# A change to a kernel

A Trainium2 kernel in raw Bass. Each change is traced through the code before it is run; then its result is given, and at the end why.

## The inputs

From the reference program:

~~~python
D_MODEL = 2048
BATCH = 1
SEQ = 256
DEPTH = 4
N_MIXERS = 4
N_SSD = (DEPTH + 3) // 4
N_FOX = (DEPTH + 2) // 4
N_MLA = (DEPTH + 1) // 4
N_S5 = DEPTH // 4
ALPHA = (2.0 * DEPTH) ** 0.25
BETA = (8.0 * DEPTH) ** -0.25
LN_EPS = 1e-5
RMS_EPS = 1e-6
Q_BLOCK = 128
SSD_EXPAND = 2
SSD_D_INNER = SSD_EXPAND * D_MODEL
SSD_HEADDIM = 64
SSD_HEADS = SSD_D_INNER // SSD_HEADDIM
SSD_GROUPS = 8
SSD_STATE = 128
SSD_CONV = 4
SSD_CHUNK = 128
SSD_CONV_DIM = SSD_D_INNER + 2 * SSD_GROUPS * SSD_STATE
SSD_IN_DIM = SSD_D_INNER + SSD_CONV_DIM + SSD_HEADS
DT_PROJ_SCALE = 0.1
FOX_HEADS = 16
FOX_HEAD_DIM = D_MODEL // FOX_HEADS
FOX_WIDTH = FOX_HEADS * FOX_HEAD_DIM
FOX_IN_DIM = 4 * FOX_WIDTH + FOX_HEADS
FGATE_PROJ_SCALE = 0.1
MLA_HEADS = 16
MLA_Q_RANK = 512
MLA_KV_RANK = 512
MLA_NOPE = 128
MLA_ROPE = 64
MLA_V = 128
MLA_WIDTH = MLA_HEADS * MLA_V
MLA_IN_DIM = MLA_Q_RANK + MLA_KV_RANK + MLA_ROPE + MLA_WIDTH
ROPE_BASE = 10000.0
S5_WIDTH = D_MODEL
S5_GROUP = 16
def setup_inputs(seed=0):
    out = dict(first_inputs(seed))
    for name, value in second_inputs(seed + 1).items():
        if name != "x":
            out[name + "_2"] = value
    return out
def setup_inputs(seed=0):
    import zlib
    import numpy as np
    out = dict(_drawn_inputs(seed))
    spreads = {}
    factors = {'ssd_conv_b': 5.59,
     'ssd_norm_w': 8.0,
     'mla_q_norm': 8.0,
     'mla_kv_norm': 8.0,
     's5_lambda_re': 64.0,
     's5_lambda_im': 64.0,
     's5_log_step': 64.0,
     's5_b_re': 64.0,
     's5_b_im': 64.0,
     's5_c_re': 64.0,
     's5_c_im': 64.0,
     's5_d': 6.666,
     's5_w_glu': 2.892,
     's5_b_glu': 8.0,
     'g_mix_2': 3.149,
     'diff_lambda_2': 4.531,
     'diff_subln_2': 5.566,
     'g_cross_2': 8.0,
     'g_mem_2': 8.0,
     'g_ffn_2': 4.094,
     'conv_b_2': 28.654,
     'g_final_2': 7.703}
    for name, (base, spread) in spreads.items():
        noise = np.random.default_rng([zlib.crc32(name.encode()), seed]).standard_normal(out[name].shape)
        drawn = base * np.exp(spread * noise) if base else spread * noise
        out[name] = jnp.asarray(drawn.astype(out[name].dtype))
    for name, factor in factors.items():
        out[name] = (out[name] * factor).astype(out[name].dtype)
    return out
~~~

## The kernel

This version passes the check below. Parts that the changes do not touch are left out, as marked.

~~~python
from contextlib import ExitStack
import numpy as np
import concourse.bass as bass
from concourse import mybir
F32 = mybir.dt.float32
F32R = mybir.dt.float32r
I32 = mybir.dt.int32
ACT = mybir.ActivationFunctionType
ALU = mybir.AluOpType
AX = mybir.AxisListType
P = 128
T = 256
TT = T // P
D = 2048
# ... lines 15 to 19 left out
LEAD = 3
# ... lines 21 to 29 left out
CHUNKS5 = 16
FOX_SLOT = SSD_GROUPS * 16 + 1
MLA_SLOT = FOX_SLOT + 4 * 20 + 1
S5_SLOT = MLA_SLOT + 9 + 4 * 12
CKV_SLOT = S5_SLOT + 64
MIX_SLOT = CKV_SLOT + 8
# ... lines 36 to 40 left out
    at = [0]
# ... lines 42 to 154 left out
C_ID, C_TRI, C_TRIQ, C_ONES = 0, 128, 256, 384
# ... lines 156 to 160 left out
CONSTS = C_NHALF + 64
# ... lines 162 to 187 left out
def arrays(w):
# ... lines 189 to 192 left out
    con, hot, add = shape_constants()
# ... lines 194 to 225 left out
class At:
    def __init__(self, first, step=0, it=None):
        self.first, self.step, self.it = first, step, it
    def plus(self, k):
        return At(self.first + k, self.step, self.it)
    def over(self, k):
        assert self.step % k == 0
        return At(self.first // k, self.step // k, self.it)
    def times(self, k):
        return At(self.first * k, self.step * k, self.it)
    def value(self):
        return self.first if self.it is None else self.it * self.step + self.first
def wait(engine, sem, at, k=0):
    at = at.plus(k) if isinstance(at, At) else At(at + k)
    if at.it is not None:
        assert at.step + at.first > 0
        engine.wait_ge(sem, at.value())
    elif at.first > 0:
        engine.wait_ge(sem, at.first)
class Claims:
# ... lines 246 to 253 left out
    def claim(self, pair):
        if self.it is None:
            self.used[pair] += 1
            return At(self.used[pair] - 1)
        self.local[pair] += 1
        return At(self.used[pair] - self.start * self.step[pair] + self.local[pair] - 1, self.step[pair], self.it)
# ... lines 260 to 262 left out
def program(nc, a, keep):
    def sb(name, shape, dt=F32, within=keep):
        return within.enter_context(nc.sbuf_tensor(name, shape, dt))
    def sem(name):
        return keep.enter_context(nc.semaphore(name))
    acc = sb("acc", [P, TT, D])
    XH = sb("XH", [P, KC, T], F32R)
    XL = sb("XL", [P, KC, T], F32R)
    with ExitStack() as loads:
        raw = sb("raw", [P, RING, SLOT], F32, loads)
    WL = sb("WL", [P, RING, SLOT], F32R)
# ... lines 274 to 276 left out
    con = sb("con", [P, CONSTS])
# ... lines 278 to 294 left out
    ident = con[:, C_ID:C_ID + P]
    tri = con[:, C_TRI:C_TRI + P]
    triq = con[:, C_TRIQ:C_TRIQ + P]
# ... lines 298 to 330 left out
    with ExitStack() as s:
# ... lines 332 to 371 left out
        with ExitStack() as s2:
            toep = sb("toep", [P, 16, 384], within=s2)
            with ExitStack() as s3:
                rows2 = sb("rows2", [P, D], within=s3)
# ... lines 376 to 381 left out
            cprob = toep_row[:, 0:D].rearrange("p (h q k) -> p h q k", h=MEM_HEADS, q=TT)
            cprobT = toep_row[:, D:2 * D].rearrange("p (h n) -> p h n", h=MEM_HEADS)
# ... lines 384 to 391 left out
    with ExitStack() as s:
# ... lines 393 to 403 left out
        d5 = sb("d5", [P, CHUNKS5], within=s)
# ... lines 405 to 412 left out
        rows5 = con[:, C_TRI:C_MASK].rearrange("p (k j r i) -> p k j r i", k=2, j=4, r=3)
# ... lines 414 to 422 left out
    bank = [banks[:, i, :] for i in range(8)]
# ... lines 424 to 427 left out
    direct_dram = nc.dram_tensor("direct_scratch", [CHUNKS5, P, P], F32, kind="Internal").ap()
# ... lines 429 to 431 left out
    hi_ready = sem("hi_ready")
    lo_ready = sem("lo_ready")
    slots_used = sem("slots_used")
# ... lines 435 to 441 stand in the diff
    xh_ready = sem("xh_ready")
    xl_ready = sem("xl_ready")
# ... lines 444 to 470 left out
    x_silu = sem("x_silu")
    back_done = sem("back_done")
# ... lines 473 to 479 stand in the diff
    decay_ready = sem("decay_ready")
    m_ready = sem("m_ready")
# ... lines 482 to 524 left out
    direct_ready = sem("direct_ready")
    direct_stored = sem("direct_stored")
    rows_ready = sem("rows_ready")
    turns_stored = sem("turns_stored")
    turns_loaded = [sem(f"turns_loaded{i}") for i in range(2)]
    trig_ready = sem("trig_ready")
# ... lines 531 to 537 stand in the diff
    y5h_ready = sem("y5h_ready")
# ... lines 539 to 545 stand in the diff
    gnat_ready = sem("gnat_ready")
    unat2_ready = sem("unat2_ready")
    gT_done = sem("gT_done")
# ... lines 549 to 578 left out
    def slot_width(n):
# ... lines 580 to 582 left out
        r = n.first + n.step - MIX_SLOT
        if not 0 <= r < CROSS_SLOT - MIX_SLOT:
            return SLOT
        return 4 * 384 if r < 8 or (r - 8) % 12 < 8 else 2 * N
    EARLY = {x + LEAD for x in (FOX_SLOT, MLA_SLOT, S5_SLOT, MIX_SLOT, CROSS_SLOT, FFN_SLOT)}
    def split_high(act, n, early=False):
        if n.it is None and (n.first >= SLOTS or (n.first in EARLY and not early)):
            return
        wait(act, raw_loaded[n.first % RING], n.over(RING).times(16), 16)
        wait(act, slots_used, n, 1 - PARTS)
        at = slice(0, slot_width(n))
        nc.scalar.activation(WH[:, n.first % PARTS, at], raw[:, n.first % RING, at], ACT.Copy).then_inc(hi_ready, 1)
    def split_low(dve, n, early=False):
        if n.it is None and (n.first >= SLOTS or (n.first in EARLY and not early)):
            return
        wait(dve, hi_ready, n, 1)
        at = slice(0, slot_width(n))
        nc.vector.tensor_tensor(WL[:, n.first % RING, at], raw[:, n.first % RING, at],
                                WH[:, n.first % PARTS, at].bitcast(F32), ALU.subtract).then_inc(lo_ready, 1)
    def first_lows(pool, slot, r):
        pool.wait_ge(src_ready, 4 * (r - 1) + 2)
        for n in range(slot, slot + (1 if slot == S5_SLOT else 2)):
            low_in_halves(pool, n)
    def low_in_halves(pool, n):
# ... lines 607 to 609 left out
        for lo in (0, half):
            at = slice(lo, lo + half)
# ... lines 612 to 614 left out
    def products(pe, n, chunks, width, pair, first, last, xh=XH, xl=XL, k0=0, cols=None, done=True, only=None,
                 tts=range(TT)):
        wait(pe, lo_ready, n, 1)
        place, low = n.first % PARTS, n.first % RING
        wh = WH[:, place, 0:chunks * width].rearrange("p (k n) -> p k n", k=chunks)
        wl = WL[:, low, 0:chunks * width].rearrange("p (k n) -> p k n", k=chunks)
        lo, hi = cols or (0, width)
        for k in only or range(chunks):
            for tt in tts:
                out = pairs[pair][tt][:, lo:hi]
                at = slice(tt * P, tt * P + P)
                start, stop = first and k == 0, last and k == chunks - 1
                nc.tensor.matmul(out, xh[:, k0 + k, at], wh[:, k, lo:hi], start=start, stop=False)
                nc.tensor.matmul(out, xh[:, k0 + k, at], wl[:, k, lo:hi], start=False, stop=False)
                ins = nc.tensor.matmul(out, xl[:, k0 + k, at], wh[:, k, lo:hi], start=False, stop=stop)
        if done:
            ins.then_inc(slots_used, 1)
        return ins
    def products_across(pe, n, pair, s, ks=range(4)):
# ... lines 634 to 637 left out
        for k in ks:
            for c in range(4):
                out = banks[:, 2 * pair + c // 2, (c % 2) * T:(c % 2) * T + T]
                at = slice(c * P, c * P + P)
# ... lines 642 to 645 left out
        if ks[-1] == 3:
            ins.then_inc(slots_used, 1)
    def out_products_of(pe, claims, n, c, pair, chunks=4, first=0):
        wait(pe, free[pair], claims.claim(pair))
        products(pe, n.plus(c), chunks, N, pair, True, True, YH, YL, k0=first)
    def begin_half(pe, claims, slot, chunks, begun, c, upto):
        if begun[c] == 0 and c % 2 == 0:
            wait(pe, free[c // 2], claims.claim(c // 2))
        half_products(pe, At(slot + c), chunks, bank[c][:, :], 0, range(begun[c], upto))
        begun[c] = upto
    def last_products(pe, claims, slot, i, source, chunks=4, begun=(0, 0, 0, 0), turn_second=None, beside=None):
        for tt in range(TT):
            for c in range(4):
# ... lines 659 to 664 left out
                if c % 2 == 0 and (tt or not begun[c]):
                    wait(pe, free[c // 2], claims.claim(c // 2))
                rest = range(0 if tt else begun[c], chunks)
                half_products(pe, At(slot + c), chunks, bank[c][:, :], tt, rest).then_inc(slots_used if tt else half_done, 1)
                if tt == 1 and c == 2 and i is not None:
                    turn_groups(pe, i, source, 0, 2)
        if i is not None:
            turn_groups(pe, i, source, 2, 4)
    def half_products(pe, n, chunks, out, tt, ks):
# ... lines 674 to 677 left out
        at = slice(tt * P, tt * P + P)
# ... lines 679 to 683 left out
    def first_products(pe, claims, n, width, pair, i, source, ends=True):
        wait(pe, free[pair], claims.claim(pair))
        for s in range(2):
            pe.wait_ge(xl_ready, 8 * i + s + 1)
            products(pe, n.plus(s), 4, width, pair, s == 0, False, k0=4 * s, tts=(0,), done=False)
        turn_groups(pe, i, source, 4, 6)
        for s in range(2):
            pe.wait_ge(xl_ready, 8 * i + 4 + s + 1)
            products(pe, n.plus(s), 4, width, pair, s == 0, False, k0=4 * s, tts=(1,))
            turn_groups(pe, i, source, 6 + s, 7 + s)
        pe.wait_ge(xl_ready, 8 * i + 7)
        products(pe, n.plus(2), 4, width, pair, False, False, k0=8)
# ... lines 696 to 701 stand in the diff
            dve.wait_ge(half_done, half_count[0])
        else:
            dve.wait_ge(slots_used, slot + c + 1)
        at = acc[:, tt, c * N:c * N + N]
        ins = nc.vector.tensor_tensor(at, at, bank[c][:, :], ALU.add)
        if c % 2:
            ins.then_inc(free[c // 2], 1)
# ... lines 709 to 711 left out
    def add_out(dve, n, c, pair):
        wait(dve, slots_used, n, c + 1)
        for tt in range(TT):
            at = acc[:, tt, c * N:c * N + N]
            ins = nc.vector.tensor_tensor(at, at, pairs[pair][tt][:, :], ALU.add)
        ins.then_inc(free[pair], 1)
    def evacuate(act, dst, pair, n, width=N):
        wait(act, slots_used, n, 1)
        for tt in range(TT):
            ins = nc.scalar.activation(dst[:, tt, 0:width], pairs[pair][tt][:, 0:width], ACT.Copy)
        ins.then_inc(free[pair], 1)
# ... lines 723 to 727 left out
    def narrow_products(pe, n, out):
# ... lines 729 to 736 left out
        ins.then_inc(slots_used, 1)
    def keep_busy(pe, out, count):
        for _ in range(count):
            nc.tensor.transpose(out, ident, ident)
    def turn_groups(pe, i, source, lo, hi):
# ... lines 742 to 749 stand in the diff
            for k in range(4):
                ins = nc.tensor.transpose(bank[4 + q % 4][:, k * P:k * P + P],
                                          rows_of(source, tt, slice((c + k) * P, (c + k + 1) * P)), ident)
            ins.then_inc(xt_done, 1)
    def turn_high(act, i, lo=0, hi=8):
        for q in range(lo, hi):
            tt, c = q // 4, 4 * (q % 4)
            if i == 5:
                act.wait_ge(slots_used, CKV_SLOT + 2 * (q % 4) + 2)
            act.wait_ge(xt_done, 8 * i + q + 1)
            nc.scalar.activation(XH[:, c:c + 4, tt * P:tt * P + P],
                                 bank[4 + q % 4][:, :].rearrange("p (k t) -> p k t", k=4), ACT.Copy).then_inc(xh_ready, 1)
    def turn_low(dve, i, lo=0, hi=8):
        for q in range(lo, hi):
            tt, c = q // 4, 4 * (q % 4)
            dve.wait_ge(xh_ready, 8 * i + q + 1)
            at = (slice(None), slice(c, c + 4), slice(tt * P, tt * P + P))
            nc.vector.tensor_tensor(XL[at], bank[4 + q % 4][:, :].rearrange("p (k t) -> p k t", k=4),
                                    XH[at].bitcast(F32), ALU.subtract).then_inc(xl_ready, 1)
    def scale_residual(dve):
        for tt in range(TT):
            nc.vector.tensor_scalar(acc[:, tt, :], acc[:, tt, :], ALPHA, None, ALU.mult)
        dve.drain()
    turn_after = {0: 0, 1: 0, 2: 1, 3: 2, 4: 3, 5: 5, 6: 6, 7: 7}
    HALVES = [(tt, slice(h * D // 2, (h + 1) * D // 2)) for tt in range(TT) for h in range(2)]
    def statistics(dve, source, c):
        dve.drain()
        for tt in range(TT):
            nc.vector.bn_stats(stats[:, tt, c, :], source[:, tt, c * N:c * N + N])
    def last_out(dve, slot, i, norm, begun=False, low_second=None, beside=None):
# ... lines 780 to 790 left out
        if i is not None:
            turn_low(dve, i, 0, 2)
        add_half(dve, slot, 1, 3)
        norm(dve, 1)
        if i is not None:
            turn_low(dve, i, 2, 6)
            dve.wait_ge(lo_ready, slot + 3 + LEAD)
            split_low(dve, At(slot + 3 + LEAD))
            turn_low(dve, i, 6, 7)
            split_low(dve, At(slot + 4 + LEAD), True)
            turn_low(dve, i, 7, 8)
    def last_splits(act, slot, i, begun=False):
# ... lines 803 to 805 left out
        if i is not None:
            turn_high(act, i, 0, 2)
        split_high(act, At(slot + 2 + LEAD))
        if i is not None:
            turn_high(act, i, 2, 4)
        split_high(act, At(slot + 3 + LEAD))
        if i is not None:
            turn_high(act, i, 4, 6)
            split_high(act, At(slot + 4 + LEAD), True)
            turn_high(act, i, 6, 8)
    def aggregate(dve, tt, of=stats):
# ... lines 817 to 837 left out
        def norm(dve, tt, of=stats):
# ... lines 839 to 856 left out
        for tt in range(TT):
# ... lines 858 to 873 left out
    def ssd_tensor(pe, claims):
# ... lines 875 to 888 left out
        def turn_half(g, tt):
            wait(pe, normed, g, 1 + tt)
            for k in range(4):
                ins = nc.tensor.transpose(bank[6 + k // 2][:, (k % 2) * T + tt * P:(k % 2) * T + tt * P + P],
                                          yn[:, tt, k * P:k * P + P], ident)
# ... lines 894 to 903 left out
        def group(g, n, first, last):
            wait(pe, free[1], claims.claim(1))
            for s in range(4):
                products(pe, n.plus(s), 4, N, 1, s == 0, s == 3, k0=4 * s)
# ... lines 908 to 911 left out
            wait(pe, free[0], claims.claim(0))
            products(pe, n.plus(4), 4, N, 0, True, False)
# ... lines 914 to 919 left out
            for k in range(6):
                for tt in range(TT):
                    source = natx[:, tt, k * P:k * P + P] if k < 4 else natbc[:, tt, (k - 4) * P:(k - 3) * P]
                    ins = nc.tensor.transpose(bank[4 + k // 2][:, (k % 2) * T + tt * P:(k % 2) * T + tt * P + P],
                                              source, ident)
            ins.then_inc(turned, 1)
            for s in range(1, 4):
                products(pe, n.plus(4 + s), 4, N, 0, False, s == 3, k0=4 * s)
            wait(pe, x_silu, g, 1)
            for tt in range(TT):
                for k in range(4):
                    nc.tensor.transpose(bank[4 + tt][:, k * P:k * P + P], xc[:, k, tt * P:tt * P + P], ident)
            nc.tensor.transpose(bank[6][:, 0:P], xc[:, 4, 0:P], ident).then_inc(back_done, 1)
# ... lines 933 to 937 left out
            if first:
                wait(pe, free[1], claims.claim(1))
            for c in range(3):
                if first:
                    products(pe, o.plus(c), 4, 256, 1, c == 0, False, k0=4 * c)
# ... lines 943 to 947 left out
            if first:
                products(pe, o.plus(3), 4, 256, 1, False, True, k0=12)
# ... lines 950 to 955 left out
            nc.tensor.matmul(bank[4][:, :], xc[:, 5, P:T], state[:, :], start=True, stop=True).then_inc(yoff_done, 1)
            if not first and not last:
# ... lines 958 to 964 stand in the diff
            group(At(i), At(1 + 16 * i), False, False)
        group(At(SSD_GROUPS - 1), At(1 + 16 * (SSD_GROUPS - 1)), False, True)
        pe.wait_ge(yl_ready, SSD_GROUPS)
        last_products(pe, claims, FOX_SLOT - 4, 1, acc, turn_second=lambda: turn_half(At(SSD_GROUPS - 1), 1))
# ... lines 969 to 1076 left out
    def ssd_vector(dve):
        dve.wait_ge(params_loaded, 16 * 5)
        nc.vector.tensor_scalar(hrow[:, :], hrow[:, :], 0.5, None, ALU.mult)
        def time_steps(n):
            wait(dve, slots_used, n, 1)
# ... lines 1082 to 1176 left out
        def weighted(g, k):
            c, half = k // 2, k % 2
            wait(dve, decay_ready, g.times(4), k + 1)
            nc.vector.tensor_tensor(em[:, c, 4 * half:4 * half + 4, :], decay[:, k % 2, :, :],
                                    cbm[:, c:c + 1, :].to_broadcast([P, 4, P]), ALU.mult).then_inc(m_ready, 1)
        def group(g, n, first, last):
            if g.it is None:
                xs = slice(4 * g.first, 4 * g.first + 4)
                bc = slice(32 + g.first, 48, 8)
# ... lines 1186 to 1236 left out
            dve.drain()
            nc.vector.tensor_tensor(by_head(xdte[:, :]), by_head(xdt[:, 0, :]), wide(heads(ea[:, 0, :], g)),
# ... lines 1239 to 1245 stand in the diff
            o = n.plus(8)
            if first:
# ... lines 1248 to 1332 left out
        for tt in range(TT):
# ... lines 1334 to 1349 left out
        for j, at in enumerate((0, K_AT[kind])):
# ... lines 1351 to 1389 left out
        for tt in range(TT):
            ins = nc.tensor.transpose(bank[7][:, T + tt * P:T + tt * P + P], yh[:, tt, :], ident)
        ins.then_inc(headT_done, 1)
    def head_to_sbuf(act, m, p, pair, n, kind):
        wait(act, slots_used, n, 1)
        wait(act, head_ready, m, -1)
        for tt in range(TT):
            ins = nc.scalar.activation(nat[:, p, tt, 0:WIDTH[kind]], pairs[pair][tt][:, 0:WIDTH[kind]], ACT.Copy)
        ins.then_inc(free[pair], 1)
# ... lines 1399 to 1476 left out
        for tt in range(TT):
# ... lines 1478 to 1495 left out
        for tt in range(TT):
# ... lines 1497 to 1503 left out
    def fox_tensor(pe, claims):
# ... lines 1505 to 1514 left out
        def body(m, n, first):
            o = 0
            for h in range(4):
# ... lines 1518 to 1521 left out
                else:
                    wait(pe, free[pair], claims.claim(pair))
# ... lines 1524 to 1550 left out
    def last_heads_tensor(pe, claims, m, kind, slot, i, source, chunks=4, begun=None):
# ... lines 1552 to 1620 left out
    def fox_vector(dve):
        def forget_gates(n):
            dve.wait_ge(params_loaded, 16 * 6)
            wait(dve, slots_used, n, 1)
# ... lines 1625 to 1687 left out
    def mla_tensor(pe, claims):
        first_products(pe, claims, At(MLA_SLOT), N, 0, 2, acc)
        wait(pe, free[1], claims.claim(1))
# ... lines 1691 to 1694 left out
        wait(pe, free[1], claims.claim(1))
        products(pe, At(z), 4, N, 1, True, False)
        pe.wait_ge(kpe_rows, 1)
        for tt in range(TT):
# ... lines 1699 to 1712 left out
        for tt in range(TT):
# ... lines 1714 to 1718 left out
        def up_queries(n, pair):
            wait(pe, free[pair], claims.claim(pair))
# ... lines 1721 to 1741 left out
        def body(m, n):
# ... lines 1743 to 1747 left out
            wait(pe, free[1], claims.claim(1))
# ... lines 1749 to 1888 left out
    def mla_vector(dve):
# ... lines 1890 to 1896 left out
        for tt in range(TT):
# ... lines 1898 to 1915 left out
        dve.wait_ge(slots_used, MLA_SLOT + 9)
# ... lines 1917 to 2041 left out
    def s5_tensor(pe, claims):
        def across(i, ks=range(4)):
            pair, s = BLOCK5[i]
            if s == 0 and ks[0] == 0:
                wait(pe, free[pair], claims.claim(pair))
            if i >= 32 and ks[0] == 0:
                pe.wait_ge(y5l_ready, s + 1)
            products_across(pe, At(S5_SLOT + i), pair, s, ks)
        def turn_inputs(c):
# ... lines 2051 to 2053 left out
            for x in range(2):
                for j in range(4):
                    ins = nc.tensor.transpose(bank[4 + 2 * x][:, j * P:j * P + P],
                                              bs5[:, x, j, :, :].rearrange("p s i -> p (s i)"), ident)
# ... lines 2058 to 2068 left out
        def direct_of(c):
            pe.wait_ge(csel_ready, c + 1)
            pe.wait_ge(wb_ready, c + 1)
            for x in range(2):
                for j in range(4):
                    ins = nc.tensor.matmul(bank[4][32 * j:32 * j + 32, 0:P], bs5[:, x, j, 0, :],
                                           cs5[:, x, j, 0:4, :].rearrange("p n i -> p (n i)"),
                                           start=x == 0, stop=x == 1)
            ins.then_inc(direct_done, 1)
        def outputs_of(c):
            pe.wait_ge(state_made, c + 1)
            pe.wait_ge(direct_ready, 16 * 4 * (c + 1))
# ... lines 2081 to 2089 left out
        pe.wait_ge(xl_ready, 25)
        keep_busy(pe, bank[4][:, 0:P], 60)
        turn_groups(pe, 3, acc, 4, 6)
        for i in range(4):
            pe.wait_ge(xl_ready, 28 + i + 1)
            across(i)
            if i < 2:
                turn_groups(pe, 3, acc, 6 + i, 7 + i)
        turn_inputs(0)
# ... lines 2099 to 2107 stand in the diff
            outputs_of(c)
            across(i + 1, (2,))
            if c + 1 < CHUNKS5:
# ... lines 2111 to 2114 left out
        def outs(j, i, swap=0):
            pe.wait_ge(o5l_ready, j + 1)
            for c in range(4):
                out_products_of(pe, claims, At(S5_SLOT + i), c, (c + swap) % 2)
        def gate(j, i, pair):
            wait(pe, free[pair], claims.claim(pair))
            for s in range(4):
                products_across(pe, At(S5_SLOT + i + s), pair, s)
# ... lines 2123 to 2129 left out
        for c in range(4):
            out_products_of(pe, claims, At(S5_SLOT + 56), c, c % 2)
            if c == 1:
                pe.wait_ge(rvec_ready, 1)
                turn_groups(pe, 4, memory, 0, 4)
        turn_groups(pe, 4, memory, 4, 8)
# ... lines 2136 to 2138 left out
    def s5_scalar(act):
        n = S5_SLOT
# ... lines 2141 to 2149 left out
        def ring(c):
            nc.scalar.activation(ring5[:, :, 1:64], co5[:, R4, 4 * c:4 * c + 4].unsqueeze(2).to_broadcast([P, 4, 63]),
# ... lines 2152 to 2165 left out
        def rows_of_chunk(c):
            four = slice(4 * c, 4 * c + 4)
# ... lines 2168 to 2185 left out
        def highs(q):
            nc.scalar.activation(XH[:, 4 * q:4 * q + 4, :], uy5[:, 4 * q:4 * q + 4, :], ACT.Copy).then_inc(y5h_ready, 1)
        def keep_z(b):
            act.wait_ge(slots_used, n + 16 + 4 * b + 4)
            pair = b % 2
            nc.scalar.activation(z5[:, 4 * b:4 * b + 4, :].rearrange("p c t -> p (c t)"),
                                 banks[:, 2 * pair:2 * pair + 2, :].rearrange("p b n -> p (b n)"),
                                 ACT.Copy).then_inc(free[pair], 1)
# ... lines 2194 to 2201 left out
        act.wait_ge(slots_used, n + 4)
        stack(0, (0, 1), range(16))
        act.drain().then_inc(u4_ready, 1)
# ... lines 2205 to 2214 stand in the diff
                trig(c + 1)
                ring(c + 1)
            if c == 0:
                stack(0, (2, 3), range(16))
            if c == 1:
                stack(0, (3, 4), range(16)).then_inc(free[0], 1)
            b = c // 2
            if 2 <= c < 8:
                if c % 2 == 0:
                    act.wait_ge(slots_used, n + 4 * b + 4)
                    stack(b, (0, 4), range(8))
                else:
                    stack(b, (0, 4), range(8, 16)).then_inc(free[b % 2], 1)
# ... lines 2228 to 2232 left out
            if c + 1 < CHUNKS5:
# ... lines 2234 to 2243 left out
        highs(3)
# ... lines 2245 to 2249 left out
        def glu(j, pair, last):
            nc.scalar.activation(tz5[:, :, :], z5[:, 4 * j:4 * j + 4, :], ACT.Tanh, scale=0.5).then_inc(ztanh_ready, 1)
            act.wait_ge(slots_used, n + last + 1)
# ... lines 2253 to 2255 left out
            ins.then_inc(free[pair], 1)
            act.drain().then_inc(gtanh5_ready, 1)
        def high_gated(j, last):
            act.wait_ge(o5_ready, j + 1)
            if last:
                act.wait_ge(slots_used, n + last)
# ... lines 2262 to 2279 left out
        turn_high(act, 4, 0, 4)
# ... lines 2281 to 2283 left out
        turn_high(act, 4, 4, 8)
        split_to(66)
    def s5_vector(dve):
        n = S5_SLOT
# ... lines 2288 to 2292 left out
        def select(target, kind, powers, t1, t2, c):
            four = slice(4 * c, 4 * c + 4)
            shape = [P, 4, powers, 32]
            re, im = (pows5[:, x, 0:powers, kind, four].rearrange("p n j -> p j n").unsqueeze(3).to_broadcast(shape)
                      for x in range(2))
            lo, hi = (rows5[:, kind, :, r:r + 2, :].rearrange("p j r i -> p j (r i)").unsqueeze(2).to_broadcast(shape)
# ... lines 2299 to 2304 left out
            for h in range(2):
                at = slice(64 * h, 64 * h + 64)
# ... lines 2307 to 2320 left out
        def scan(c):
            dve.wait_ge(v_done, c + 1)
            dve.wait_ge(trig_ready, c + 1)
# ... lines 2324 to 2331 stand in the diff
            dve.wait_ge(ring_ready, c + 1)
# ... lines 2333 to 2339 stand in the diff
            if c:
                dve.wait_ge(y5_done, c)
            one, two, three, four = (q4[:, i, :].rearrange("p (j k) -> p j k", j=4)[:, :, 0:63] for i in range(4))
            nc.vector.tensor_tensor(x5[:, 0, :, 1:64], one, four, ALU.subtract)
            nc.vector.tensor_tensor(x5[:, 1, :, 1:64], two, three, ALU.add)
            dve.drain().then_inc(state_made, 1)
        def direct(c):
            dve.wait_ge(direct_done, c + 1)
            if c:
                dve.wait_ge(direct_stored, 16 * c)
            nc.vector.scalar_tensor_tensor(dn5[:, 0:32], jump5[:, :], d5[:, c:c + 1], bank[4][:, 0:32], ALU.mult, ALU.add)
            nc.vector.tensor_copy(dn5[:, 32:P], bank[4][:, 32:P])
            dve.drain().then_inc(direct_copied, 1)
        def lows(q):
            dve.wait_ge(y5h_ready, q + 1)
            at = (slice(None), slice(4 * q, 4 * q + 4), slice(None))
            nc.vector.tensor_tensor(XL[at], uy5[at], XH[at].bitcast(F32), ALU.subtract).then_inc(y5l_ready, 1)
# ... lines 2357 to 2363 left out
        for q in range(4):
            at = slice(32 * q, 32 * q + 32)
# ... lines 2366 to 2375 stand in the diff
            split_low(dve, At(n + 8 + 2 * c))
            if c + 1 < CHUNKS5:
                output_tables(c + 1)
        lows(3)
# ... lines 2380 to 2384 left out
        def gate(j):
            dve.wait_ge(ztanh_ready, j + 1)
            nc.vector.scalar_tensor_tensor(tz5[:, :, :], tz5[:, :, :], 1.0, z5[:, 4 * j:4 * j + 4, :], ALU.add, ALU.mult)
# ... lines 2388 to 2394 stand in the diff
            dve.wait_ge(o5h_ready, j + 1)
            nc.vector.tensor_tensor(YL[:, :, :], q5[:, :, :], YH[:, :, :].bitcast(F32), ALU.subtract).then_inc(o5l_ready, 1)
        memory_norm = rms_norm(4, memory, memory)
        def add_outs(j, i, swap=0):
            for c in range(4):
# ... lines 2400 to 2403 left out
                elif c == 2:
                    turn_low(dve, 4, 0, 4)
# ... lines 2406 to 2426 left out
        for c in range(4):
            split_to(60 + c + LEAD)
            if c == 0:
                turn_low(dve, 4, 4, 8)
            add_out(dve, At(slot), c, c % 2)
            statistics(dve, acc, c)
# ... lines 2433 to 2509 left out
    def s5_pool(pool):
# ... lines 2511 to 2521 left out
        def place_direct(c):
# ... lines 2523 to 2528 left out
            for q in range(4):
                pool.dma_start(dt5[32 * q:32 * q + 32, :, 32 * (3 - q):P],
                               direct_dram[c].rearrange("(j i) w -> i j w", j=4)[:, :, 0:32 * (q + 1)]).then_inc(direct_ready, 16)
# ... lines 2532 to 2534 left out
    def memory_tensor(pe, claims):
        for j in range(2):
            wait(pe, free[j], claims.claim(j))
        for s in range(4):
            pe.wait_ge(xl_ready, 36 + s + 1)
            for j in range(2):
                products(pe, At(CKV_SLOT + 2 * s + j), 4, N, j, s == 0, s == 3, k0=4 * s)
        wait(pe, free[1], claims.claim(1))
# ... lines 2543 to 2549 left out
    def memory_scalar(act):
# ... lines 2551 to 2563 left out
        ins.then_inc(free[1], 1)
# ... lines 2565 to 2577 left out
        for tt in range(TT):
# ... lines 2579 to 2586 left out
    def memory_pool(pool):
        rows = a["mem"].rearrange("(t p) d -> p t d", p=P)
        pool.wait_ge(state_made, CHUNKS5)
        for tt in range(TT):
# ... lines 2591 to 2596 left out
        def store_rows(quarters):
            for q in quarters:
                pool.dma_start(rvec_dram[8 * q:8 * q + 8, :, :].rearrange("p h i -> h p i"),
                               rvec[:, :].unsqueeze(1).to_broadcast([MIX_HEADS, 8, N])).then_inc(rvec_stored, 16)
        store_rows((0,))
        pool.wait_ge(slots_used, S5_SLOT + 48)
        store_rows((1,))
        pool.wait_ge(slots_used, S5_SLOT + 50)
# ... lines 2605 to 2607 left out
        pool.wait_ge(slots_used, S5_SLOT + 54)
# ... lines 2609 to 2619 left out
        for i in range(4):
            if i:
                pool.wait_ge(slots_used, CKV_SLOT - 4 + i)
# ... lines 2623 to 2629 left out
        for i in range(5, 8):
            pool.wait_ge(slots_used, CKV_SLOT - 2 + i)
# ... lines 2632 to 2634 left out
    def mix_tensor(pe, claims):
        def body(m, n, kind, before, first):
            for h in range(2):
# ... lines 2638 to 2640 left out
                wait(pe, free[h], claims.claim(h))
# ... lines 2642 to 2738 left out
    def cross_tensor(pe, claims):
# ... lines 2740 to 2780 left out
        first_products(pe, claims, n, N, 0, 6, src, ends=False)
        products(pe, n.plus(3), 4, N, 0, False, True, k0=12, tts=(0,), done=False).then_inc(cq_half, 1)
        products(pe, n.plus(3), 4, N, 0, False, True, k0=12, tts=(1,), done=False, only=(0, 1))
        turn_query(0)
        products(pe, n.plus(3), 4, N, 0, False, True, k0=12, tts=(1,), only=(2, 3))
# ... lines 2786 to 2799 left out
    def cross_scalar(act):
# ... lines 2801 to 2805 left out
        act.wait_ge(slots_used, CROSS_SLOT + 4)
        nc.scalar.activation(nat[:, 0, 1, :], bank[1][:, :], ACT.Copy).then_inc(free[0], 1)
        act.drain().then_inc(cq_nat, 1)
        for tt in range(TT):
# ... lines 2810 to 2823 left out
    def cross_vector(dve):
# ... lines 2825 to 2843 left out
        def scaled(tt):
            dve.wait_ge(cpv_done, tt + 1)
            nc.vector.tensor_tensor(nat[:, 0, tt, :].rearrange("p (h n) -> p h n", n=P),
                                    value_bank(tt).rearrange("p (h n) -> p h n", n=P),
                                    csum[:, :, tt:tt + 1].to_broadcast([P, MEM_HEADS, P]), ALU.mult).then_inc(co_nat, 1)
# ... lines 2849 to 2880 left out
    def ffn_tensor(pe, claims):
# ... lines 2882 to 2897 left out
        def body(i, n, first, last=False):
            if first:
                first_products(pe, claims, n, N, 0, 7, src)
            else:
                wait(pe, free[0], claims.claim(0))
# ... lines 2903 to 2911 left out
            else:
                wait(pe, free[1], claims.claim(1))
# ... lines 2914 to 2917 left out
            if not first:
                for c in range(1, 4):
                    out_products_of(pe, claims, n.plus(4), c, 1 - c % 2)
                wait(pe, free[1], claims.claim(1))
# ... lines 2922 to 2924 left out
            if last:
                products(pe, u.plus(3), 4, N, 1, False, True, k0=12, tts=(0,), done=False).then_inc(up_half, 1)
# ... lines 2927 to 2940 left out
    def ffn_scalar(act):
# ... lines 2942 to 2948 left out
        def body(i, n, first, last=False):
# ... lines 2950 to 2966 left out
            if last:
# ... lines 2968 to 2970 left out
                wait(act, slots_used, u, 4)
                nc.scalar.activation(natu[:, 1, :], bank[3][:, :], ACT.Copy).then_inc(free[1], 1)
# ... lines 2973 to 2984 left out
        nc.scalar.activation(src[:, 1, D // 2:D], src[:, 1, D // 2:D], ACT.Copy, scale=powout[:, 1:2]).then_inc(scaled, 1)
    def ffn_vector(dve):
# ... lines 2987 to 3010 left out
        def last_half():
# ... lines 3012 to 3023 left out
            nc.vector.tensor_scalar(src[:, 1, 0:D // 2], src[:, 1, 0:D // 2], powout[:, 1:2], None,
                                    ALU.mult).then_inc(src_ready, 1)
        def body(i, n, first):
            dve.drain()
            at = i.times(4)
            at = slice(at.first, at.first + 4) if at.it is None else bass.ds(at.value(), 4)
# ... lines 3030 to 3074 left out
            add_half(dve, SLOTS - 4, 0, c)
        rms_norm(9, acc, src)(dve, 0)
        last_half()
# ... lines 3078 to 3085 stand in the diff
                wait(sp, slots_used, n, 1 - RING)
            source = a["stream"][n.first:n.first + 1] if n.it is None else a["stream"][bass.ds(n.value(), 1)]
            sp.dma_start(raw[:, n.first % RING, 0:width],
                         source[:, :, 0:width].rearrange("s p n -> (s p) n")).then_inc(raw_loaded[n.first % RING], 16)
        def load_each(first, after):
            for n in range(first, after):
                load(At(n))
        def load_run(first, period, count):
# ... lines 3094 to 3107 stand in the diff
        sp.wait_ge(src_ready, 34)
        sp.dma_start(a["y"][0:P, :], src[:, 0, :]).then_inc(out_stored, 16)
        sp.wait_ge(src_ready, 35)
        sp.dma_start(a["y"][P:T, 0:D // 2], src[:, 1, 0:D // 2]).then_inc(out_stored, 16)
        sp.wait_ge(scaled, 1)
        sp.dma_start(a["y"][P:T, D // 2:D], src[:, 1, D // 2:D]).then_inc(out_stored, 16)
# ... lines 3114 to 3121 stand in the diff
        pool.dma_start(cw[:, :, :], a["ssd_taps"]).then_inc(params_loaded, 16)
        pool.dma_start(nw[:, :], a["ssd_norm"]).then_inc(params_loaded, 16)
# ... lines 3124 to 3149 left out
        norm_powers(pool, S5_SLOT, 3)
# ... lines 3151 to 3159 left out
        load_norm(pool, 9)
        pool.dma_start(fw[:, :, :], a["ff_taps"]).then_inc(fw_loaded, 16)
# ... lines 3162 to 3173 stand in the diff
        s5_scalar(act)
        memory_scalar(act)
        turn_high(act, 5, 0, 6)
        split_high(act, At(MIX_SLOT + LEAD), True)
        turn_high(act, 5, 6, 8)
        mix_scalar(act)
        cross_scalar(act)
# ... lines 3181 to 3192 stand in the diff
        fox_vector(dve)
        dve.wait_ge(xt_done, 24)
# ... lines 3195 to 3198 left out
        turn_low(dve, 5, 0, 6)
        split_low(dve, At(MIX_SLOT + LEAD), True)
        turn_low(dve, 5, 6, 8)
        mix_vector(dve)
        cross_vector(dve)
        ffn_vector(dve)
# ... lines 3205 to 3211 stand in the diff
        s5_tensor(pe, claims)
        memory_tensor(pe, claims)
# ... lines 3214 to 3216 left out
def kernel(**inputs):
# ... lines 3218 to 3224 left out
    a["y"] = nc.dram_tensor("out_y", (T, D), F32, kind="ExternalOutput").ap()
    build(nc, a)
    result = run_bass_kernel_spmd(nc, [ins], core_ids=[0])
    return result.results[0]["out_y"].reshape(1, T, D)
~~~

## The check

Each version is built for the chip and then run in the instruction-level simulator with its race detector on. The run must end, and the outputs must be finite and agree with the reference within bounds. A version can fail by a data race, a semaphore race, a deadlock, NaN or inf, wrong values, a read of memory that it has not written, or a refusal by the build. The simulator fills memory that was never written with NaN and refuses most reads of bytes that still belong to an earlier tile.

## Change 1, to the kernel above

~~~diff
--- before.py
+++ after.py
@@ -435,7 +435,7 @@
     free = [sem("pair0_free"), sem("pair1_free")]
     params_loaded = sem("params_loaded")
     ident_loaded = sem("ident_loaded")
-    x_loaded = [sem(f"x_loaded{tt}") for tt in range(TT)]
+    x_loaded = [[sem(f"x_loaded{tt}{h}") for h in range(2)] for tt in range(TT)]
     norm_loaded = sem("norm_loaded")
     src_ready = sem("src_ready")
     xt_done = sem("xt_done")
@@ -473,7 +473,6 @@
     bnat_ready = sem("bnat_ready")
     xdt_ready = sem("xdt_ready")
     cb_done = sem("cb_done")
-    cb_ready = sem("cb_ready")
     acs_stored = sem("acs_stored")
     arow_loaded = sem("arow_loaded")
     seg_ready = sem("seg_ready")
@@ -531,7 +530,6 @@
     ring_ready = sem("ring_ready")
     v_done = sem("v_done")
     v_read = sem("v_read")
-    scanned = sem("scanned")
     state_made = sem("state_made")
     y5_done = sem("y5_done")
     y5_read = sem("y5_read")
@@ -539,7 +537,6 @@
     y5l_ready = sem("y5l_ready")
     ztanh_ready = sem("ztanh_ready")
     gtanh5_ready = sem("gtanh5_ready")
-    glu_read = sem("glu_read")
     o5_ready = sem("o5_ready")
     o5h_ready = sem("o5h_ready")
     o5l_ready = sem("o5l_ready")
@@ -696,6 +693,23 @@
         pe.wait_ge(xl_ready, 8 * i + 8)
         if ends:
             products(pe, n.plus(3), 4, width, pair, False, True, k0=12)
+    def opening(pe, claims):
+        pe.wait_ge(ident_loaded, 16)
+        keep_busy(pe, bank[4][:, 0:P], 16)
+        turn_groups(pe, 0, acc, 0, 2)
+        wait(pe, free[0], claims.claim(0))
+        for s in range(2):
+            pe.wait_ge(xl_ready, s + 1)
+            products(pe, At(s), 4, 256, 0, s == 0, False, k0=4 * s, tts=(0,), done=False)
+            turn_groups(pe, 0, acc, 2 + s, 3 + s)
+        turn_groups(pe, 0, acc, 4, 6)
+        for s in range(2):
+            pe.wait_ge(xl_ready, 4 + s + 1)
+            products(pe, At(s), 4, 256, 0, s == 0, False, k0=4 * s, tts=(1,))
+            turn_groups(pe, 0, acc, 6 + s, 7 + s)
+        for s in range(2, 4):
+            pe.wait_ge(xl_ready, 4 + s + 1)
+            products(pe, At(s), 4, 256, 0, False, s == 3, k0=4 * s)
     def add_half(dve, slot, tt, c):
         if tt == 0:
             half_count[0] += 1
@@ -742,8 +756,7 @@
         for q in range(lo, hi):
             tt, c = q // 4, 4 * (q % 4)
             if i == 0:
-                pe.wait_ge(x_loaded[tt], 16)
-                pe.wait_ge(ident_loaded, 16)
+                pe.wait_ge(x_loaded[tt][c // 8], 16)
             else:
                 pe.wait_ge(src_ready, 4 * turn_after[i] + 2 * tt + c // 8 + 1)
             wait(pe, xl_ready, 8 * i + q - 3)
@@ -958,7 +971,7 @@
                 wait(pe, free[0], claims.claim(0))
                 for s in range(4):
                     products(pe, n.plus(12 + s), 4, 256, 0, s == 0, s == 3, k0=4 * s)
-        first_products(pe, claims, At(0), 256, 0, 0, acc)
+        opening(pe, claims)
         narrow_products(pe, At(4), bank[7][:, 0:T])
         group(At(0), At(5), True, False)
         for i in range(1, SSD_GROUPS - 1):
@@ -1239,7 +1252,7 @@
                                     ALU.mult).then_inc(xdt_ready, 1)
             wait(dve, cb_done, g, 1)
             nc.vector.tensor_tensor(cbm[:, :, :], bank[7][:, 0:T].rearrange("p (c t) -> p c t", c=TT),
-                                    triq.unsqueeze(1).to_broadcast([P, TT, P]), ALU.mult).then_inc(cb_ready, 1)
+                                    triq.unsqueeze(1).to_broadcast([P, TT, P]), ALU.mult)
             seg(g, 0)
             split_low(dve, n.plus(7 + LEAD))
             weighted(g, 0)
@@ -2099,9 +2112,11 @@
         for c in range(CHUNKS5):
             i = 4 + 2 * c
             if c == 0:
+                direct_of(c)
                 across(i)
             inputs_of(c)
-            direct_of(c)
+            if c:
+                direct_of(c)
             if c:
                 across(i)
             across(i + 1, (0, 1))
@@ -2205,10 +2220,13 @@
         turned_inputs(0)
         stack(0, (1, 2), range(16))
         for c in range(CHUNKS5):
+            if c == 13:
+                act.wait_ge(slots_used, n + 30)
+                highs(0)
+                highs(1)
             if c == 14:
-                act.wait_ge(slots_used, n + 32)
-                for q in range(3):
-                    highs(q)
+                act.wait_ge(slots_used, n + 31)
+                highs(2)
             split_high(act, At(n + 7 + 2 * c))
             if c + 1 < CHUNKS5:
                 rows_of_chunk(c + 1)
@@ -2324,8 +2342,10 @@
             cos, sin = (trig5[:, x:x + 1, :].to_broadcast([P, 2, T]) for x in range(2))
             v = bank[5].rearrange("p (x t) -> p x t", x=2)
             nc.vector.tensor_tensor(w5[:, 0:2, :], v, cos, ALU.mult)
+            if c:
+                direct(c)
             nc.vector.tensor_tensor(w5[:, 2:4, :], v, sin, ALU.mult).then_inc(v_read, 1)
-            direct(c)
+            dve.drain()
             nc.vector.tensor_tensor(w5[:, 0, :], w5[:, 0, :], w5[:, 3, :], ALU.add)
             nc.vector.tensor_tensor(w5[:, 1, :], w5[:, 1, :], w5[:, 2, :], ALU.subtract)
             dve.drain()
@@ -2333,7 +2353,7 @@
             for x in range(2):
                 ins = nc.vector.tensor_tensor_scan(w5[:, 2 + x, :], ring5[:, :, :].rearrange("p j k -> p (j k)"), w5[:, x, :],
                                                    0.0, ALU.mult, ALU.add)
-            dve.drain().then_inc(scanned, 1)
+            dve.drain()
             nc.vector.tensor_tensor(q4[:, 0:2, :], w5[:, 2:4, :], cos, ALU.mult)
             nc.vector.tensor_tensor(q4[:, 2:4, :], w5[:, 2:4, :], sin, ALU.mult)
             dve.drain()
@@ -2366,10 +2386,14 @@
             nc.vector.tensor_copy(jump5[at, :], ident[at, 32 * q:32 * q + 32])
         dve.drain()
         for c in range(CHUNKS5):
+            if c == 0:
+                direct(c)
+            scan(c)
+            if c == 13:
+                lows(0)
+                lows(1)
             if c == 14:
-                for q in range(3):
-                    lows(q)
-            scan(c)
+                lows(2)
             split_low(dve, At(n + 7 + 2 * c))
             if c + 1 < CHUNKS5:
                 input_tables(c + 1)
@@ -2388,7 +2412,7 @@
             dve.drain()
             dve.wait_ge(gtanh5_ready, j + 1)
             nc.vector.scalar_tensor_tensor(q5[:, :, :], q5[:, :, :], 1.0, uy5[:, 4 * j:4 * j + 4, :], ALU.add, ALU.mult)
-            dve.drain().then_inc(glu_read, 1)
+            dve.drain()
             nc.vector.scalar_tensor_tensor(q5[:, :, :], q5[:, :, :], 0.25, tz5[:, :, :], ALU.mult, ALU.mult)
             dve.drain().then_inc(o5_ready, 1)
         def low_gated(j):
@@ -3078,8 +3102,9 @@
     block = keep.enter_context(nc.Block())
     @block.sync
     def _(sp):
-        def load_x(tt):
-            sp.dma_start(acc[:, tt, :], a["x"][tt * P:tt * P + P, :]).then_inc(x_loaded[tt], 16)
+        def load_x(tt, h):
+            at = slice(h * D // 2, (h + 1) * D // 2)
+            sp.dma_start(acc[:, tt, at], a["x"][tt * P:tt * P + P, at]).then_inc(x_loaded[tt][h], 16)
         def load(n):
             width = slot_width(n)
             if n.it is not None or n.first >= RING:
@@ -3094,14 +3119,23 @@
             with sp.Fori(0, count) as it:
                 for s in range(period):
                     load(At(first + s, period, it))
-        load_x(0)
-        load_each(0, 2)
-        load_x(1)
-        load_each(2, 17)
+        sp.dma_start(ident, a["con"][:, C_ID:C_ID + P]).then_inc(ident_loaded, 16)
+        load(At(0))
+        load_x(0, 0)
+        load(At(1))
+        load_x(0, 1)
+        load_x(1, 0)
+        load(At(2))
+        load_x(1, 1)
+        load_each(3, 17)
         load_run(17, 48, (SSD_GROUPS - 2) // 3)
         load_each(113, 119)
         load_run(119, 12, 18)
-        load_each(335, MIX_SLOT + 8)
+        load_each(335, S5_SLOT + 10)
+        for c in range(CHUNKS5):
+            sp.wait_ge(direct_ready, 16 * 4 * (c + 1))
+            load_each(S5_SLOT + 10 + 2 * c, S5_SLOT + 12 + 2 * c)
+        load_each(S5_SLOT + 10 + 2 * CHUNKS5, MIX_SLOT + 8)
         load_run(MIX_SLOT + 8, 12, MIX_HEADS // 2 - 1)
         load_each(CROSS_SLOT - 4, FFN_SLOT)
         load_run(FFN_SLOT, 12, 11)
@@ -3114,8 +3148,7 @@
         sp.wait_ge(out_stored, 48)
     @block.gpsimd
     def _(pool):
-        pool.dma_start(ident, a["con"][:, C_ID:C_ID + P]).then_inc(ident_loaded, 16)
-        pool.wait_ge(x_loaded[1], 16)
+        pool.wait_ge(x_loaded[1][1], 16)
         pool.dma_start(con[:, C_TRI:CONSTS], a["con"][:, C_TRI:CONSTS]).then_inc(params_loaded, 16)
         pool.dma_start(hrow[:, :], a["ssd_rows"].rearrange("o h -> (o h)").partition_broadcast(P)).then_inc(params_loaded, 16)
         pool.dma_start(hcol[:, :], a["ssd_cols"]).then_inc(params_loaded, 16)
@@ -3162,12 +3195,13 @@
         norm_powers(pool)
     @block.scalar
     def _(act):
-        turn_high(act, 0, 0, 4)
-        for n in range(LEAD):
-            split_high(act, At(n))
-        turn_high(act, 0, 4, 6)
-        split_high(act, At(LEAD))
+        split_high(act, At(0))
+        turn_high(act, 0, 0, 2)
+        split_high(act, At(1))
+        turn_high(act, 0, 2, 6)
+        split_high(act, At(2))
         turn_high(act, 0, 6, 8)
+        split_high(act, At(3))
         ssd_scalar(act)
         fox_scalar(act)
         mla_scalar(act)
@@ -3181,12 +3215,13 @@
         ffn_scalar(act)
     @block.vector
     def _(dve):
-        turn_low(dve, 0, 0, 4)
-        for n in range(LEAD):
-            split_low(dve, At(n))
-        turn_low(dve, 0, 4, 6)
-        split_low(dve, At(LEAD))
+        split_low(dve, At(0))
+        turn_low(dve, 0, 0, 2)
+        split_low(dve, At(1))
+        turn_low(dve, 0, 2, 6)
+        split_low(dve, At(2))
         turn_low(dve, 0, 6, 8)
+        split_low(dve, At(3))
         ssd_vector(dve)
         dve.wait_ge(xt_done, 16)
         scale_residual(dve)
@@ -3205,7 +3240,6 @@
     @block.tensor
     def _(pe):
         claims = Claims()
-        turn_groups(pe, 0, acc, 0, 4)
         ssd_tensor(pe, claims)
         fox_tensor(pe, claims)
         mla_tensor(pe, claims)
~~~

### Trace

1. The diff, in order.
 - `x_loaded` becomes four semaphores, one per row tile and column half.
 - `cb_ready`, `scanned` and `glu_read` lose their declarations and increments.
 - `opening` is new: PE work on slots 0 to 3, banks 0, 1 and 4 to 7.
 - `turn_groups` waits on `x_loaded[tt][c // 8]` for i == 0. Its `ident_loaded` wait moves into `opening`.
 - PE, S5: `direct_of(0)` moves ahead of `across(4)` and `inputs_of(0)`.
 - ACT, S5: `highs(0)` and `highs(1)` move to c == 13, `highs(2)` stays at c == 14, and the waits become n + 30 and n + 31.
 - DVE, S5: `direct(c)` moves inside or ahead of `scan`, and a drain is added. `lows` is split over c == 13 and c == 14.
 - SP: `ident` loads first, x loads in quarters, and `load_each(335, MIX_SLOT + 8)` is cut into three parts with `direct_ready` waits.
 - Pool: the ident load is gone, and the wait is on `x_loaded[1][1]`.
 - ACT and DVE prologues are reordered. PE loses its leading `turn_groups`.

2. `x_loaded`. Group q reads columns 4(q % 4) to 4(q % 4) + 3, so c // 8 is 0 for q % 4 in {0, 1} and 1 for {2, 3}. `load_x(tt, h)` writes columns h·1024 to h·1024 + 1023 and raises `x_loaded[tt][h]` by 16. Each half of the read meets its own wait. `ident` is written by SP, and `opening` waits for `ident_loaded` at 16 before `keep_busy`, so later PE reads follow it in order.

3. Does `opening` deadlock against the new prologues?
 - PE: turns 0 and 1. Then slot 0 for tt 0 needs `xl_ready` 1 and `lo_ready` 1. DVE does `split_low(0)`, then `turn_low(0, 2)`.
 - PE: turn 2, then slot 1 with `xl_ready` 2 and `lo_ready` 2. DVE's `split_low(1)` comes next, before `turn_low(2, 6)`.
 - PE: turn 3, then turns 4 and 5, which wait for `xl_ready` 1 and 2.
 - PE: slot 0 for tt 1 needs `xl_ready` 5, turn 6, slot 1 needs 6, turn 7. DVE's `turn_low(2, 6)` reaches 6 without turn 6, then `split_low(2)` and `turn_low(6, 8)` follow.
 - PE: slots 2 and 3 need `xl_ready` 7 and 8. ACT has the same sequence. No cycle appears.
 `slots_used` rises once each for slots 0 to 3: the tt 0 pass has `done=False`.

4. Removed semaphores. No printed line waits on `cb_ready`, `scanned` or `glu_read`. The drains that carried two of them remain. `cbm` keeps `seg`, `split_low` and the `decay_ready` wait between its write and its read.

5. `direct_of(0)` early: does it write `bank[4]` while ACT still reads the transposes of `turn_inputs(0)`? It waits for `csel_ready` 1 and `wb_ready` 1. `turned_inputs(0)` stands before ACT's loop; the line that raises `wb_ready` is left out. On DVE `direct(0)` now precedes `scan(0)` and needs only `direct_done` 1, which PE issues before `inputs_of(0)`. For c ≥ 1, PE issues `inputs_of(c)` and then `direct_of(c)`, while DVE reads `bank[5]`, does `direct(c)`, reads `bank[5]` again and raises `v_read`. `direct_of` has no wait on `v_read`, so no cycle. The added `dve.drain()` stands between the last `w5` write and the adds, which is needed because the Trainium skill's Vector engine page says a same-engine read after write is not safe by itself.

6. `highs` early. `across(i)` reads `XH` chunks 4s to 4s + 3. The last z block is slots n + 28 to n + 31, s = 0 to 3. `highs(0)` and `highs(1)` write chunks 0 to 7, last read by slots n + 28 and n + 29, and `slots_used` ≥ n + 30 means slot n + 29 is done. `highs(2)` writes chunks 8 to 11, read by slot n + 30, and n + 31 covers it. `highs(3)` no longer follows a printed n + 32 wait; the calls of `keep_z(3)`, which waits n + 32, are left out. `lows(q)` waits on `y5h_ready`, so `XL` inherits the order. Slot n + 29 finishes in PE's c == 12, whose splits and rows ACT gave at c ≤ 12, so c == 13 does not block itself.

7. SP's stream, with numbers. FOX_SLOT = 8·16 + 1 = 129. MLA_SLOT = 129 + 80 + 1 = 210. S5_SLOT = 210 + 9 + 48 = 267. CKV_SLOT = 331, MIX_SLOT = 339.
 - Unchanged: `load_run(17, 48, 2)` covers 17 to 112, `load_each(113, 119)` covers 113 to 118, `load_run(119, 12, 18)` covers 119 to 334.
 - Before: `load_each(335, 347)` gave the remaining 12 slots, and `load_run(347, ...)` continued.
 - After: `load_each(335, S5_SLOT + 10)` is `range(335, 277)`, which is empty.
 - Then c = 0 loads slots 277 and 278, c = 7 loads 291 and 292, c = 15 loads 307 and 308.
 - Then `load_each(309, 347)` loads 309 to 346.
 Slots 277 to 334 are therefore issued a second time, after slot 334 and before 335.

8. Does anything hold those second loads back? The wait `wait(sp, slots_used, n, 1 - RING)` for n = 277 asks for 278 − RING, reached long before. `direct_ready` 64 per chunk is met during S5, while SP is still inside `load_run`, which already carries slots through 334. So when slot 334 is issued (about slot 334 − RING used), `load(277)` follows at once into `raw[:, 277 % RING]`.

9. What lies in that place? `At.over` asserts that step 12 and step 48 divide by RING. For RING 6, 277 % 6 = 1, which holds slot 331; for RING 4, place 1 holds slot 333; for 12, slot 325. With RING 6 SP then knows only `slots_used` ≥ 329, so slot 331 need not be used or split. ACT's `activation(WH, raw[...])` and DVE's `tensor_tensor(WL, raw[...])` read that place, and nothing orders them before the new DMA write. The next repeats, 278, 279 and on, hit the following places in the same way. Even the earlier DMA into the place is unordered against the new one: by the Trainium skill's DMA page two DMAs on one queue are not ordered without a completion wait.

10. Further consequences. `raw_loaded[r]` rises 16 extra per repeat, so ACT's wait of 16·(n // RING) + 16 can be met by a repeated load of another slot, a semaphore race. The weights split for CKV and later slots would also be those of S5 slots, giving wrong values if the run went on.

11. Weighing. Steps 2 to 6 turn up no failure in the printed lines. The repeated range in steps 7 to 9 is arithmetic on printed constants and holds on every schedule. The earliest symptom is the unordered DMA write into a `raw` place whose current slot ACT and DVE still read, a data race. The semaphore race on `raw_loaded` is close behind. The forecast is a failure by data race.

Verdict before the run: it fails with a data race (chance of passing: 4 in 100).

### Result

The version failed with a data race.

~~~text
RaceCondition: Single-core race (core 0)
WRITE(raw) without proper synchronization with prior op WRITE(WL) which is DVE instruction #2026, but this WRITE is only synchronized with DVE instructions through #2016. The current op is SDMA packets on HWDGE queue of SP (qSPDynamicHW) engines 0,1,2,3,4,5,6,7,8,9,10,11,12,13,14,15 (#340 on engine 0).
Prior Instruction I-8033 : DVE TensorTensor wait:S[hi_ready]>=332 out=[dt.float32r@WL_set+2048:[[12288, 128], [1, 2048]]] in=[dt.float32@raw_set+2048:[[12288, 128], [1, 2048]], dt.float32@WH_set+6144:[[8192, 128], [1, 2048]]] op=AluOpType.subtract  update:S[lo_ready]++1
Current Instruction I-617 :  SP DMACopy wait:S[slots_used]>=272 out=[dt.float32@raw_set+2048:[[12288, 128], [1, 2048]]] in=[dt.float32@in_stream_set+72613888:[[2048, 128], [1, 2048]]] queue=qSPDynamicHW mode=Copy oob_is_err=True cce_op=AluOpType.bypass single_packet=False ant_dge_precooked=True  update:S[raw_loaded1]+=16
~~~

## Trying a fix

Steps 7 to 9 found it. `slots_used` >= 272 is 277 + 1 - 6, so I-617 reloads slot 277 into place 1, where DVE's I-8033 reads slot 331. The run from 119 must stop before 277, with a remainder joining it to the gated loads.

~~~diff
--- before.py
+++ after.py
@@ -3131,6 +3131,6 @@
         load_run(17, 48, (SSD_GROUPS - 2) // 3)
         load_each(113, 119)
-        load_run(119, 12, 18)
-        load_each(335, S5_SLOT + 10)
+        load_run(119, 12, 13)
+        load_each(275, S5_SLOT + 10)
         for c in range(CHUNKS5):
             sp.wait_ge(direct_ready, 16 * 4 * (c + 1))
~~~

The run now covers 119 to 274, the next call 275 and 276, the gated pairs 277 to 308, and the last call 309 onward: each slot once, in order. The new risk is that the `direct_ready` waits now really delay loads. Chunk c releases slot S5_SLOT + 10 + 2c, while the printed split of chunk c is only S5_SLOT + 7 + 2c, so a deadlock looks unlikely. A race elsewhere in the large change may still have been hidden. Chance of passing: 85 in 100.

The patched version passed the check.

The run confirms that the slot sequence was the fault, and it meets no deadlock or race elsewhere in the change; the patched version was not run on a chip. The patch cures the fault, adds no wait and keeps the `direct_ready` gates. "only S5_SLOT + 7 + 2c" is false: DVE also prints `split_low(dve, At(n + 8 + 2 * c))`. That slot too is released before chunk c's gate, so the argument stands.

## Why change 1 failed

The deciding rule is the code's own: `load` waits `slots_used` with `1 - RING`, which frees a ring place only for the slot RING after its present one. The count protects the place only while SP issues the slots of that place once each and in order. Before the change `load_run(119, 12, 18)` was followed by `load_each(335, MIX_SLOT + 8)`, which kept that order.

A chip would be harmed too (not run): the code lets S5 weights overwrite a later slot's, and the extra `raw_loaded` counts shift later waits.

The trace in hindsight. The forecast of a data race was right. Step 7 decided it, and steps 8 and 9 carried it to a ring place.

Step 9 tried RING 4, 6 and 12 because its value is left out; the message settles 6. It named the DVE instruction, but as a read of `raw`; the message reports that `tensor_tensor`'s write of `WL`. `WL` is allocated after the `loads` stack that held `raw` closes, and the equal offsets in the message fit the two sharing bytes, which step 9 did not connect.

Step 10's miscounted `raw_loaded` and wrong weights were not seen, since the run stopped at the race; the patched version has no repeated load, so neither remains. Steps 5 and 6 rested partly on left-out lines (the raise of `wb_ready`, the calls of `keep_z`); the patched version keeps those changes and passed the check.

To carry over. When a load sequence is cut to insert waits, write out the first and last slot of every `load_each` and `load_run` and check that they join without gap, empty range or repeat. A refill's `slots_used` wait protects a ring place only if the slots of that place are issued once each and in order.
